# A change to a kernel

A Trainium2 kernel in raw Bass. Each change is traced through the code before it is run; then its result is given, and at the end why.

## The inputs

From the reference program:

~~~python
D_MODEL = 1024
BATCH = 1
SEQ = 512
DEPTH = 2
N_A_LAYERS = DEPTH // 2
N_B_LAYERS = DEPTH - N_A_LAYERS
HEAD_DIM = 64
SB_HEADS = D_MODEL // HEAD_DIM
NSA_HEADS = D_MODEL // HEAD_DIM
NSA_KV_GROUPS = 4
NSA_HPG = NSA_HEADS // NSA_KV_GROUPS
CMP_LEN = 32
CMP_STRIDE = 16
CMP_HIDDEN = 256
SEL_LEN = 64
SEL_TOPK = 16
WINDOW = 512
D_FF = 4 * D_MODEL
ROPE_THETA = 500000.0
ROT_DIM = HEAD_DIM // 4
Q_BLOCK = 128
NORM_EPS = 1e-5
NEG = -1e30
FORCED_SCORE = 1e6
DEPTH_2 = 1
MIX_WIDTH = D_MODEL
SWA_Q_HEADS = 8
SWA_KV_HEADS = 2
SWA_GROUP = SWA_Q_HEADS // SWA_KV_HEADS
WINDOW_2 = 128
BLOCK = 128
DIFF_HEADS = 4
DIFF_VDIM = 2 * HEAD_DIM
SWA_Q_COLS = SWA_Q_HEADS * HEAD_DIM
SWA_KV_COLS = SWA_KV_HEADS * HEAD_DIM
DIFF_QK_COLS = DIFF_HEADS * 2 * HEAD_DIM
DIFF_V_COLS = DIFF_HEADS * DIFF_VDIM
IN_COLS = SWA_Q_COLS + 2 * SWA_KV_COLS + 2 * DIFF_QK_COLS + DIFF_V_COLS
SWA_OUT = SWA_Q_HEADS * HEAD_DIM
DIFF_OUT = DIFF_HEADS * DIFF_VDIM
MEM_LEN = 256
CROSS_HEADS = 4
def setup_inputs(seed=0):
    out = dict(first_inputs(seed))
    for name, value in second_inputs(seed + 1).items():
        if name != "x":
            out[name + "_2"] = value
    return out
def setup_inputs(seed=0):
    import zlib
    import numpy as np
    out = dict(_drawn_inputs(seed))
    spreads = {}
    factors = {'kv_norm': 8.0,
     'nsa_gate_b': 4.53,
     'g_mix_2': 4.641,
     'sinks_2': 8.0,
     'lambda_q1_2': 6.379,
     'lambda_k1_2': 4.569,
     'lambda_k2_2': 4.039,
     'g_diff_2': 5.433,
     'g_cross_2': 8.0,
     'g_mem_2': 8.0,
     'g_mlp_2': 10.011,
     'g_final_2': 8.33}
    for name, (base, spread) in spreads.items():
        noise = np.random.default_rng([zlib.crc32(name.encode()), seed]).standard_normal(out[name].shape)
        drawn = base * np.exp(spread * noise) if base else spread * noise
        out[name] = __import__('jax').numpy.asarray(drawn.astype(out[name].dtype))
    for name, factor in factors.items():
        out[name] = (out[name] * factor).astype(out[name].dtype)
    return out
~~~

## The kernel

This version passes the check below. Parts that the changes do not touch are left out, as marked.

~~~python
import concourse.bass as bass
from concourse import mybir
from concourse.alu_op_type import AluOpType as ALU
from contextlib import ExitStack
import numpy as np
F32 = mybir.dt.float32
F32R = mybir.dt.float32r
I32 = mybir.dt.int32
ACT = mybir.ActivationFunctionType
AXL = mybir.AxisListType
P = 128
S = 512
D = 1024
KT = D // P
QT = S // P
MEM = 256
HD = 64
# ... lines 18 to 20 left out
NCP = 32
# ... lines 22 to 46 left out
def build_program(nc, dram, out):
    b = FIRST
    with ExitStack() as ctx:
# ... lines 50 to 59 left out
        KB = 1024
# ... lines 61 to 70 left out
        AOFF = base[0]
        base[0] += 48 * KB
        NOFF = base[0]
# ... lines 74 to 77 left out
        k_cmp = place("k_cmp", [P, 4, 2, NCP])
        v_cmp = place("v_cmp", [P, 4, HD])
        gates = place("gates", [P, QT, 48])
        pcmp = place("pcmp", [P, S])
# ... lines 82 to 85 left out
        m_cmp = place("m_cmp", [P, QT, NCP])
        ident = place("ident", [P, P])
# ... lines 88 to 130 left out
        q_plain = place("q_plain", [P, KT, S], at=AOFF)
# ... lines 132 to 135 left out
        cmpT = place("cmpT", [P, 2, S], at=NOFF + KB)
# ... lines 137 to 176 left out
        ps = ctx.enter_context(nc.psum_tensor("ps", [P, 8, S], F32))
# ... lines 178 to 203 left out
        n_s, n_mx, n_nm, n_p, n_rc, n_pn, n_pv, n_ohi, n_olo = (sem("n_" + n) for n in (
            "s", "mx", "nm", "p", "rc", "pn", "pv", "ohi", "olo"))
        n_t, n_c0, n_c1 = sem("n_t"), sem("n_c0"), sem("n_c1")
# ... lines 207 to 257 left out
        def scalar_tile(act, name, t, squares=True, splits=True, final=None):
# ... lines 259 to 265 left out
            for src, n, g, hi, lo in k["splits"] if splits else []:
                act.activation(hi[:, t, 0:n], src[:, t, :], ACT.Copy, scale=1.0 if g is None else g[:, t:t + 1]).then_inc(hhi_ready, 1)
# ... lines 268 to 273 left out
        def vector_tile(dve, name, t, squares=True, splits=True):
# ... lines 275 to 284 left out
            for p, (src, n, g, into) in enumerate(k["squares"] if squares else []):
                dve.wait_ge(sq_ready, k["s0"] + m * t + p + 1)
                if t > 0 and not (k["parts"] == "columns" and t == KT - 1):
                    wait(dve, acc_ready, k["a0"] + m * (t - 1) + p)
                    dve.tensor_tensor(into[:, 0:n], into[:, 0:n], square_of(name, t, p)[:, 0:n], ALU.add).then_inc(acc_ready, 1)
            if squares and k["parts"] == "double" and t == KT - 1:
                dve.wait_ge(acc_ready, k["a1"] - 1)
                dve.scalar_tensor_tensor(out=acc2, in0=acc, scalar=EPS, in1=acc2, op0=ALU.mult, op1=ALU.add).then_inc(acc_ready, 1)
        def scalar_memory(act, first, n):
            for t in range(first, first + n):
                act.wait_ge(mem_landed, 16)
                act.activation(m_hi[:, t, :], mem[:, t, :], ACT.Copy, scale=g_of("mem")[:, t:t + 1]).then_inc(mem_hi, 1)
                wait(act, mem_added, t - 1)
                act.activation((macc if t == 0 else msq)[:, :], mem[:, t, :], ACT.Square).then_inc(mem_squared, 1)
        def vector_memory(dve, first, n):
            for t in range(first, first + n):
# ... lines 301 to 304 left out
                if t > 0:
                    wait(dve, mem_added, t - 1)
                    dve.tensor_tensor(macc[:, :], macc[:, :], msq[:, :], ALU.add).then_inc(mem_added, 1)
# ... lines 308 to 349 left out
        def vector_root(dve, name):
# ... lines 351 to 355 left out
            if k["parts"] != "T":
                n = 2 if k["parts"] == "memory" else QT
# ... lines 358 to 416 left out
        def gained_parts(blk):
# ... lines 418 to 421 left out
            return [(BLK * k, HD if blk == GATE else BLK, g[:, k:k + 1]) for k in range(KT)]
# ... lines 423 to 426 left out
        def scalar_split(act, blk, par, half):
            act.wait_ge(raw_landed[par], 16 * half + 16)
            wait(act, tile_done, 2 * blk - 2)
            if is_gained(blk):
                parts = gained_parts(blk)
                for i, (at, n, g) in enumerate(parts):
                    ins = act.activation(of_block(w_hi, par, at, n), of_block(w_raw, par, at, n), ACT.Copy, scale=g)
# ... lines 434 to 437 left out
            act.activation(w_hi[:, par, :, :], w_raw[:, par, :, :], ACT.Copy).then_inc(hi_ready, 1)
# ... lines 439 to 465 left out
        def part_of_first(c):
            return slice(2 * c, 2 * c + 2)
        def scalar_first(act):
            for c in range(4):
                act.wait_ge(*((w_landed[c], 16) if c < 3 else (raw_landed[0], 16)))
                act.activation(w_hi[:, 0, part_of_first(c), :], w_raw[:, 0, part_of_first(c), :],
                               ACT.Copy).then_inc(wf_hi if c < 3 else hi_ready, 1)
# ... lines 473 to 487 left out
        def tensor_first(pe):
            pe.wait_ge(tile_free, 2)
            for k in range(KT):
# ... lines 491 to 493 left out
                for j in (0, 1):
                    w = slice(j * P, j * P + P)
# ... lines 496 to 498 left out
        def tensor_block_T(pe, blk, par, r_hi, r_lo, n, ready=None, tiles=(0, 1), root=None, order=tuple(range(KT)), last=None, inner=None,
# ... lines 500 to 505 left out
            for j in tiles:
# ... lines 507 to 509 left out
                for k in order:
# ... lines 511 to 520 left out
                    w = slice(j * P, j * P + P)
# ... lines 522 to 527 left out
            for j in tiles if late else ():
                for k in behind:
                    if j == 0:
                        wait(pe, *(ready(k) if callable(ready) else (ready[0], ready[1] + ready[2] * k + 1)))
                    w = slice(j * P, j * P + P)
# ... lines 533 to 625 left out
        def vector_residual(dve, name):
            first = NORMS[name]["first"]
            for q in range(4):
                next_split(dve, "vector", first, 0, q)
                for j in (0, 1):
                    t = 2 * q + j
                    dve.wait_ge(tile_done, 2 * first + t + 1)
                    dve.tensor_tensor(x[:, t, :], ps[:, 2 * ((first + q) % 2) + j, :], x[:, t, :], ALU.add).then_inc(tile_free, 1)
# ... lines 634 to 643 left out
        def to_N(dve, dst):
            def evacuate(i, u, j, bank):
                return dve.tensor_tensor(dst[:, 2 * j:2 * j + 2, span(BLK * (2 * i + u), BLK)],
                                         ps[:, bank, :].rearrange("p (a b) -> p a b", a=2),
                                         rcol[:, 2 * j:2 * j + 2].unsqueeze(2).broadcast_to([P, 2, BLK]), ALU.mult)
# ... lines 649 to 747 left out
        def scalar_mlp(act, m, name, following):
            first = b["mlp%d" % m]
            def hidden(slot):
# ... lines 751 to 759 left out
                act.activation(o_hi[:, t:t + 2, :], hid_buf[:, :, :], ACT.Copy).then_inc(hid_hi, 1)
            def plain_quarters(slot):
# ... lines 762 to 765 left out
                act.activation(w_hi[:, par, 4:8, :], w_raw[:, par, 4:8, :], ACT.Copy).then_inc(plain_high, 1)
                act.activation(quarter(0, 0, w_hi[:, par, :, :]), quarter(0, 0, w_raw[:, par, :, :]), ACT.Copy).then_inc(plain_high, 1)
            def sums(slot):
                n = SEVENS * m + HIDDEN[slot] - PLAIN
                act.wait_ge(sums_made, 4 * n + 3)
                act.activation(sum_hi[:, 0:3, :, :], sum_raw[:, 0:3, :, :], ACT.Copy).then_inc(sums_high, 1)
                act.wait_ge(sums_made, 4 * n + 4)
                act.activation(sum_hi[:, 3, :, :], sum_raw[:, 3, :, :], ACT.Copy).then_inc(hi_ready, 1)
            def copy_product(slot):
                n = SEVENS * m + HIDDEN[slot] - PLAIN
                act.wait_ge(product_done, n + 1)
                act.activation(first_product[:, :], ps[:, extra_bank(slot) + 1, 0:BLK], ACT.Copy).then_inc(product_copied, 1)
            def gained():
                g = NORMS[name]["splits"][0][2]
                act.wait_ge(tok_made, 4 * m + 1)
                for k in range(4):
                    ins = act.activation(tok_raw[:, 0, k, :], tok_raw[:, 0, k, :], ACT.Copy, scale=g[:, k:k + 1])
                ins.then_inc(tok_gained, 1)
            def tokens_high():
                act.wait_ge(tok_made, 4 * m + 4)
                for i in (0, 2):
                    act.activation(tok_hi[:, i:i + 2, :, :], tok_raw[:, i:i + 2, :, :], ACT.Copy).then_inc(tok_high, 1)
# ... lines 788 to 810 left out
        def vector_mlp(dve, m, name, following):
            first = b["mlp%d" % m]
            def sums_and_lows(slot):
# ... lines 814 to 819 left out
                dve.tensor_tensor(sum_raw[:, 0, :, :], quarter(1, 0, raw), quarter(1, 1, raw), ALU.add).then_inc(sums_made, 1)
# ... lines 821 to 834 left out
            def add_products(slot):
# ... lines 836 to 840 left out
                twice = lambda ap: ap.unsqueeze(1).broadcast_to([P, 2, BLK])
# ... lines 842 to 844 left out
                dve.tensor_tensor(q[:, 0:2, :], two(low), twice(first_product[:, :]), ALU.add).then_inc(product_added, 1)
                dve.wait_ge(product_added, 3 * n + 1)
                dve.tensor_tensor(q[:, 2, :], ps[:, c, BLK:2 * BLK], q[:, 1, :], ALU.add).then_inc(product_added, 1)
                dve.wait_ge(product_added, 3 * n + 2)
                dve.tensor_tensor(q[:, 1:4:2, :], twice(ps[:, c, 0:BLK]), q[:, 1:3, :], ALU.add).then_inc(product_added, 1)
                dve.wait_ge(product_added, 3 * n + 3)
                dve.tensor_tensor(q[:, 1:3, :], two(low + 1), q[:, 1:3, :], ALU.add).then_inc(tile_free, 2)
                dve.wait_ge(tile_free, 4 + 2 * blk + 2)
                dve.scalar_tensor_tensor(out=hid_buf[:, :, :], in0=hid_buf[:, :, :], scalar=0.0,
                                         in1=rstd[:, :].unsqueeze(1).broadcast_to([P, 2, S]),
# ... lines 855 to 867 left out
            def output(slot):
                blk, v = first + slot, OUTPUT[slot]
                for i in (0, 2):
                    t, bank = 4 * (v % 2) + i, output_bank(blk, slot, i)
                    dve.wait_ge(tile_done, 2 * blk + i // 2 + 1)
                    dve.tensor_tensor(x[:, t:t + 2, :], ps[:, bank:bank + 2, :], x[:, t:t + 2, :], ALU.add).then_inc(tile_free, 1)
            def late_output(t):
                dve.wait_ge(*late_done_at(m, t))
                dve.tensor_tensor(x[:, t, :], ps[:, late_bank(first, t), :], x[:, t, :],
                                  ALU.add).then_inc(late_free_at(m, t)[0], 2 if t in (0, 4, 7) else 1)
# ... lines 878 to 932 left out
        def half_at(h, n):
            return S * h + HD * n if n < 8 else 2 * S + P * h + HD * (n - 8)
        def turn_half(pe, h, at, tile):
            rows, to = slice(HD * h, HD * h + HD), flat[:, 4 * S + at:4 * S + at + HD]
            mm = pe.transpose(to, tile[rows, :], ident[rows, rows])
            return mm
        def both_halves(turned, n):
            first, halves = (turned[:, 0:2 * S], 0) if n < 8 else (turned[:, 2 * S:10 * P], 8)
            return first.rearrange("p (a b) -> p a b", a=2)[:, :, HD * (n - halves):HD * (n - halves) + HD]
# ... lines 942 to 956 left out
        def tensor_sb(pe):
            def scores(k):
                p = k // 2
                for i in (0, 1):
# ... lines 961 to 963 left out
                    for e in (0, 1):
                        r = slice(HD * e, HD * e + HD)
# ... lines 966 to 968 left out
            def turn(k):
                pe.wait_ge(k_scan, k + 1)
                wait(pe, k_c, k)
                for h, n in TURN_ORDER:
# ... lines 973 to 976 left out
                    mm = turn_half(pe, h, half_at(h, n), left_of(k)[:, n // 5, at:at + P])
# ... lines 978 to 980 left out
            def values(k):
# ... lines 982 to 985 left out
                for n, (j, t) in enumerate(BLOCKS[k % 2]):
                    for e in (0, 1):
                        mm = pe.matmul(by_halves(ps[HD * e:HD * e + HD, 7, P * t:P * t + P]), v_sb[:, j, P * p + HD * e:P * p + HD * e + HD],
# ... lines 989 to 1011 left out
        def scalar_sb(act):
            def beta(k):
                wait(act, k_t, k - 2)
                for i in (0, 1):
# ... lines 1016 to 1018 left out
                    act.activation(left_of(k)[:, :, at:at + w], ps[:, bank:bank + 2, 0:w], ACT.Sigmoid,
                                   scale=-HD ** -0.5).then_inc(k_left, 1)
            def copy(k):
                act.wait_ge(k_t, k + 1)
                wait(act, k_pv, k - 1)
                act.activation(leftT[:, k % 2, :, :].rearrange("p a b -> p (a b)"), flat[:, 4 * S:4 * S + 10 * P],
                               ACT.Copy, bias=-1.0).then_inc(k_c, 1)
            def high(k):
                if k >= 0 and k % 2:
                    act.wait_ge(k_pv, k + 1)
                    act.activation(o_hi[:, k // 2, :], ps[:, 7, :], ACT.Copy).then_inc(k_hi, 1)
# ... lines 1030 to 1038 left out
        def scalar_steps(act, first):
            for t in (first, first + 1):
                act.wait_ge(k_step, t + 1)
                act.activation(o_hi[:, t, :], step_raw[:, t, :], ACT.Copy, scale=g_of("mix0")[:, t:t + 1]).then_inc(k_shi, 1)
# ... lines 1043 to 1089 left out
        def tensor_cross(pe):
            def scores(h):
                wait(pe, c_p, h)
                pe.wait_ge(inputs_low, inputs_done(h, "q"))
                for t in range(QT):
                    for kc in range(2):
                        rows = slice(P * t, P * t + P)
# ... lines 1097 to 1100 left out
            def turn(h):
# ... lines 1102 to 1104 left out
                for j in range(2):
                    for t in range(QT):
                        mm = pe.transpose(ps[:, TURN_BANK + j, P * t:P * t + P], x_probs[:, h % 2, t, P * j:P * j + P], ident[:, :])
                mm.then_inc(c_t, 1)
            def values(h):
# ... lines 1110 to 1117 left out
                for mt in range(2):
                    for j in range(2):
                        if h < SPLIT_VALUES:
                            cols = slice(P * mt, P * mt + P)
# ... lines 1122 to 1145 left out
        def scalar_cross(act):
            def expo(h):
                act.wait_ge(c_nm, h + 1)
                wait(act, c_t, h - 1)
                for t in range(QT):
# ... lines 1151 to 1153 left out
            def copy(h):
                act.wait_ge(c_t, h + 1)
                wait(act, c_pv, h - 1)
                if h < SPLIT_VALUES:
                    act.activation(x_turned_hi[:, h % 2, :, :], ps[:, TURN_BANK:TURN_BANK + 2, :], ACT.Copy).then_inc(c_c0, 1)
                    return
                act.activation(x_probsT[:, h % 2, 0, :], ps[:, TURN_BANK, :], ACT.Copy).then_inc(c_c0, 1)
            def high_inputs(h):
                act.wait_ge(tile_free, 4 + 2 * b["cq"])
                act.activation(mk_hi[:, 2 * h:2 * h + 2, :], mk_raw[:, h, 0:2, :], ACT.Copy).then_inc(inputs_high, 1)
                act.wait_ge(tile_free, 4 + 2 * (b["cq"] + h + 1))
                for kc in range(2):
                    ins = act.activation(q_hi[:, 2 * h + kc, :], q_raw[:, 2 * h + kc, :], ACT.Copy)
                ins.then_inc(inputs_high, 1)
                if h < SPLIT_VALUES:
                    act.activation(v_hi(h), c_v[:, :, MEM * h:MEM * h + MEM], ACT.Copy).then_inc(inputs_high, 1)
# ... lines 1170 to 1172 left out
            def high(h):
                act.wait_ge(c_pv, h + 1)
                for mt in range(2):
                    ins = act.activation(o_hi[:, 2 * h + mt, :], ps[:, VALUE_BANK[h] + mt, :], ACT.Copy)
# ... lines 1177 to 1193 left out
        def vector_cross(dve):
            def largest(h):
                dve.wait_ge(c_s, h + 1)
                dve.tensor_reduce(x_max[:, h, :], flat[:, S * SCORE_BANK:S * SCORE_BANK + QT * MEM].rearrange("p (a b) -> p a b", a=QT),
# ... lines 1198 to 1251 left out
        def pool_cross(pool):
            for h in range(HEADS):
                pool.wait_ge(c_rc, h + 1)
                for t in range(QT):
# ... lines 1256 to 1282 left out
        def diff_rows(c):
            return slice(HD * c, HD * c + HD)
        def tensor_mixed(pe):
# ... lines 1286 to 1311 left out
            def turn(n):
# ... lines 1313 to 1318 left out
                if n < ND:
                    for m, (j, t) in enumerate(blocks(n)):
                        at = block_at(n, j, t)
                        mm = pe.transpose(flat[:, 4 * S + P * m:4 * S + P * m + P], weights_of(n)[:, 0, at:at + P], ident[:, :])
                else:
                    for e in (0, 1):
                        for m, (j, t) in enumerate(blocks(n)):
                            at = block_at(n, j, t)
                            for h in (0, 1):
                                mm = turn_half(pe, h, S * h + HD * (e * len(blocks(n)) + m), weights_of(n)[:, e, at:at + P])
                mm.then_inc(f_t, 1)
            def values(n):
# ... lines 1331 to 1339 left out
                else:
# ... lines 1341 to 1346 left out
                    for m, (j, t) in enumerate(blocks(n)):
                        for e in (0, 1):
                            mm = pe.matmul(by_halves(ps[HD * e:HD * e + HD, 6 + p % 2, P * t:P * t + P]),
                                           va[:, j, HD * (p // 2):HD * (p // 2) + HD], both_halves(turned, e * len(blocks(n)) + m),
                                           start=(n % 2 == 0 and m == 0), stop=(n % 2 == 1 and m == 3))
                mm.then_inc(f_pv, 1)
            def turn_diff(i):
                pe.wait_ge(f_mx, 2 * NF - 4)
                wait(pe, d_lo, 2 * i)
                for h in (2 * i, 2 * i + 1):
                    pe.wait_ge(d_scaled, h + 1)
                    for t in range(QT):
                        mm = pe.transpose(ps[:, 2 + h % 2, P * t:P * t + P], od[:, h, P * t:P * t + P], ident[:, :])
# ... lines 1360 to 1389 left out
        def scalar_mixed(act):
# ... lines 1391 to 1401 left out
            def copy(n):
# ... lines 1403 to 1405 left out
                act.activation(f_probsT[:, n % 2, :, :].rearrange("p a b -> p (a b)")[:, 0:w], flat[:, 4 * S:4 * S + w],
                               ACT.Copy).then_inc(f_c0, 1)
            def high(n):
                if n >= ND and n % 2:
                    p = n // 2 - 4
                    act.wait_ge(f_pv, n + 1)
                    act.activation(o_hi[:, p, :], ps[:, 6 + p % 2, :], ACT.Copy).then_inc(f_hi, 1)
# ... lines 1413 to 1417 left out
            def high_diff(i):
                for h in (2 * i, 2 * i + 1):
                    act.wait_ge(d_turned, i + 1)
                    act.activation(o_hi[:, 4 + h, :], ps[:, 2 + h % 2, :], ACT.Copy, scale=gdiff[:, 0:1]).then_inc(d_hi, 1)
            def value_copy(act):
                act.wait_ge(va_turned, 1)
                act.activation(va[:, :, :].rearrange("p a b -> p (a b)"), ps[:, 7, :], ACT.Copy).then_inc(va_ready, 1)
# ... lines 1425 to 1443 left out
        def vector_mixed(dve):
            def largest(n):
                wait(dve, f_t, n - 3)
                for i in (0, 1):
# ... lines 1448 to 1451 left out
                    for e in (0, 1):
                        lowest = BIG if n < ND else nsink[:, 2 * (n // 2 - 4) + e:2 * (n // 2 - 4) + e + 1]
                        ins = dve.tensor_tensor_reduce(weights_of(n)[:, e, at:at + w], ps[:, bank(n, i, e), off:off + w], mask, -HD ** -0.5, lowest,
                                                       ALU.add, ALU.min, f_min[:, n % 4, e, i:i + 1])
# ... lines 1456 to 1459 left out
            def combine(n):
# ... lines 1461 to 1463 left out
                for i in (0, 1):
                    t, at, k0, w = part(n, i)
                    ins = dve.scalar_tensor_tensor(out=weights_of(n)[:, 0, at:at + w], in0=weights_of(n)[:, 0, at:at + w],
                                                   scalar=f_rcp[:, n % 4, 0, i:i + 1], in1=weights_of(n)[:, 1, at:at + w],
                                                   op0=ALU.mult, op1=ALU.add)
# ... lines 1469 to 1476 left out
            def output(n):
                if n % 2 == 0:
                    return
                if n < ND:
# ... lines 1481 to 1483 left out
                    if h == 3:
                        dve.wait_ge(d_od, 4)
                        for t in range(QT):
                            tile = od[:, h, P * t:P * t + P]
                            ins = dve.tensor_tensor_reduce(d_sq[:, P * t:P * t + P], tile, tile, 1.0, 0.0, ALU.mult, ALU.add,
# ... lines 1489 to 1494 left out
            def sums(h):
                dve.wait_ge(d_squared, h + 1)
                dve.tensor_reduce(d_sum[:, h, :], d_sq[:, :].rearrange("p (a b) -> p a b", a=QT), AXL.X,
                                  ALU.add).then_inc(d_summed, 1)
            def scale_diff(i):
                if i == 0:
                    dve.wait_ge(d_rstd, 1)
                for h in (2 * i, 2 * i + 1):
                    tiles = od[:, h, :].rearrange("p (a b) -> p a b", a=QT)
                    dve.tensor_tensor(tiles, tiles, d_sum[:, h, :].unsqueeze(2).broadcast_to([P, QT, P]),
# ... lines 1505 to 1545 left out
        def pool_mixed(pool):
# ... lines 1547 to 1554 left out
            for n in range(NF):
# ... lines 1556 to 1558 left out
                if n >= ND:
                    for i in (0, 1):
                        t, at, k0, w = part(n, i)
                        both = weights_of(n)[:, :, at:at + w]
                        ins = pool.tensor_tensor(both, both, f_rcp[:, n % 4, :, i].unsqueeze(2).broadcast_to([P, 2, w]), ALU.mult)
# ... lines 1564 to 1580 left out
            units.insert(2 if g == 0 else 0, (g, None, 0, 0))
            NSA += units
        NU = len(NSA)
        CMP_AT = [NSA.index((g, None, 0, 0)) for g in range(GROUPS)]
        TURN_AT = {4 + 3 * i: 6 + i for i in range(6)}
        EARLY_N = 2
        LAST_OF = {p: max(n for n in range(NU) if NSA[n][1] == p) for p in range(2 * GROUPS)}
        n_keys = (k_slc, k_win)
        def probs_of(n):
            return n_early[:, n, :, :] if n < EARLY_N else n_probs[:, n % 4, :, :]
        def score_at(n, i, e):
            return (4 if n < EARLY_N else 0) + 2 * i + e
        def n_heads(n):
            return sum(NSA[m][1] is not None for m in range(n))
        def tensor_nsa(pe):
            def scores(n):
                g, p, half, br = NSA[n]
                if p is None:
                    wait(pe, n_mx, 2 * n)
                    if g == 0:
# ... lines 1601 to 1609 stand in the diff
                    pe.wait_ge(t_turned, 5 + p)
                for i in (0, 1):
                    t, at, w = segment(half, i)
                    wait(pe, n_mx, 2 * (n - 1) + i + 1)
                    for e in (0, 1):
                        r = slice(HD * e, HD * e + HD)
                        mm = pe.matmul(ps[:, score_at(n, i, e), 0:w], q_rot[r, p, P * t:P * t + P], n_keys[br][r, g, 0:w],
                                       start=True, stop=True)
                    mm.then_inc(n_s, 1)
            def turn(n):
                g, p, half, br = NSA[n]
                pe.wait_ge(n_pn, n + 1)
                if n == 0:
                    pe.wait_ge(n_mx, 2 * EARLY_N)
                wait(pe, n_c0, n)
# ... lines 1625 to 1631 stand in the diff
                        at = segment(half, TILES[half].index(t))[1] + P * j
                        if (h, m) == FIRST_OF_SHARED:
                            pe.wait_ge(n_upper, n_heads(n) + 1)
                        mm = turn_half(pe, h, half_at(h, m), probs_of(n)[:, m // 5, at:at + P])
                        if (h, m) == LAST_OF_SHARED:
                            mm.then_inc(n_upper, 1)
                mm.then_inc(n_t, 1)
            def values(n):
                g, p, half, br = NSA[n]
                if p is None:
                    return
                rows = lambda e: slice(HD * e, HD * e + HD)
                if half + br == 0:
                    wait(pe, n_olo, p)
                pe.wait_ge(n_c0, n + 1)
                pe.wait_ge(n_c1, n_heads(n) + 1)
                if half + br == 2:
                    pe.wait_ge(n_c0, CMP_AT[g] + 1)
                    for e in (0, 1):
                        hh = 2 * (p % 2) + e
                        r = slice(NCP * hh, NCP * hh + NCP)
                        pe.matmul(ps[rows(e), 7, :], v_cmp[r, g, :], cmpT[r, g % 2, :], start=False, stop=False)
                for m, (j, t) in enumerate(BLOCKS[half]):
                    for e in (0, 1):
                        mm = pe.matmul(by_halves(ps[rows(e), 7, P * t:P * t + P]), v_kv[:, j, BLK * br + HD * g:BLK * br + HD * g + HD],
# ... lines 1657 to 1664 left out
            def rest():
# ... lines 1666 to 1676 left out
                pe.wait_ge(n_mx, 2 * NU)
# ... lines 1678 to 1684 left out
                values(NU - 2)
                values(NU - 1)
            return first_scores, lambda: scores(1), rest, {1: second, 4: third, 7: fourth}
        def scalar_nsa(act):
            def expo(n):
                g, p, half, br = NSA[n]
                if p is None:
                    act.wait_ge(n_nm, g + 1)
                    act.activation(pcmp[:, :], pcmp[:, :], ACT.Exp, scale=HD ** -0.5).then_inc(n_p, 1)
                    return
                act.wait_ge(n_mx, 2 * n + 2)
                for i in (0, 1):
                    t, at, w = segment(half, i)
                    for e in (0, 1):
                        ins = act.activation(probs_of(n)[:, e, at:at + w], probs_of(n)[:, e, at:at + w], ACT.Exp, scale=-1.0,
                                             bias=n_min[:, n % 4, e, i:i + 1], accum_out=n_sum[:, n % 4, e, i:i + 1])
                ins.then_inc(n_p, 1)
            def copy(n):
                g, p, half, br = NSA[n]
                act.wait_ge(n_t, n + 1)
# ... lines 1705 to 1711 stand in the diff
                               flat[:, 5 * S:4 * S + 10 * P], ACT.Copy).then_inc(n_c0, 1)
            def high(n):
                p = NSA[n][1]
                if p is not None and LAST_OF[p] == n:
                    act.wait_ge(n_pv, n_heads(n) + 1)
                    act.activation(o_hi[:, p, :], ps[:, 7, :], ACT.Copy).then_inc(n_ohi, 1)
            for m in range(NU + 5):
                if 1 <= m < NU + 1:
                    expo(m - 1)
                if 5 <= m < NU + 5:
                    high(m - 5)
                if m == 2:
                    copy(0)
                if 4 <= m < NU + 3:
                    copy(m - 3)
                if m == 3:
                    scalar_turn(act, 11)
        rows_of = lambda ap: ap.rearrange("p (a b) -> p a b", b=NCP)
        cmp4 = lambda ap: ap.rearrange("p (a b) -> p a b", a=QT)
        over_rows = lambda k: cstat[:, k, :].unsqueeze(2).broadcast_to([P, 16, NCP])
        def vector_nsa(dve):
            def largest(n):
                g, p, half, br = NSA[n]
# ... lines 1735 to 1743 stand in the diff
                    dve.tensor_tensor(rows_of(pcmp[:, :]), rows_of(pcmp[:, :]), over_rows(0), ALU.subtract).then_inc(n_nm, 1)
                    return
                wait(dve, n_t, n - 3)
                for i in (0, 1):
                    t, at, w = segment(half, i)
                    dve.wait_ge(n_s, 2 * n + i + 1)
                    for e in (0, 1):
                        ins = dve.tensor_tensor_reduce(probs_of(n)[:, e, at:at + w], ps[:, score_at(n, i, e), 0:w], m_causal[:, S - w:S],
                                                       -HD ** -0.5, BIG, ALU.add, ALU.min, n_min[:, n % 4, e, i:i + 1])
                    ins.then_inc(n_mx, 1)
            def inverse(n):
                g, p, t, br = NSA[n]
                dve.wait_ge(n_p, n + 1)
                if p is None:
                    dve.tensor_reduce(cstat[:, 1, :], rows_of(pcmp[:, :]), AXL.X, ALU.add).then_inc(cs_sum, 1)
                    dve.tensor_tensor(cmp4(cstat[:, 2, :]), gates[:, :, 4 * g:4 * g + 4],
                                      anyv[:, :].unsqueeze(2).broadcast_to([P, QT, 4]), ALU.mult).then_inc(cs_gate, 1)
                    dve.wait_ge(cs_sum, 2 * g + 1)
                    dve.reciprocal(cstat[:, 1, :], cstat[:, 1, :]).then_inc(cs_sum, 1)
# ... lines 1763 to 1798 left out
        def pool_nsa(pool):
# ... lines 1800 to 1809 left out
            for n in range(NU):
                g, p, half, br = NSA[n]
                pool.wait_ge(n_rc, n + 1)
                if p is None:
                    pool.tensor_tensor(rows_of(pcmp[:, :]), rows_of(pcmp[:, :]), over_rows(3), ALU.mult).then_inc(n_pn, 1)
# ... lines 1815 to 1818 left out
        def turned_rows(r):
            if r < 4:
                return kv_nat[:, 4 + r, :], kv_nat[:, 4 + r, :]
            return q_plain[:, r - 4, :], q_rot[:, r - 4, :]
# ... lines 1823 to 1830 left out
        def scalar_turn(act, r):
# ... lines 1832 to 1835 left out
            for to, at, sign in HALVES:
                ins = act.activation(swap_of(r)[to:to + 32, :], src[at:at + 32, :], ACT.Copy, scale=sign)
# ... lines 1838 to 1844 left out
        def vector_turned_sum(dve, r):
# ... lines 1846 to 1848 left out
            dve.tensor_tensor(dst, dst, swap_of(r), ALU.add).then_inc(t_turned, 1)
# ... lines 1850 to 1853 left out
        def scalar_swap(act, first, n):
            for k in range(first, first + n):
                act.wait_ge(tile_free, 4 + 2 * b["in"] + k + 1)
                wait(act, r_turned, k - 7)
                for to, at, sign in HALVES:
                    ins = act.activation(swapped[to:to + 32, k % 8, :], inp[at:at + 32, k, :], ACT.Copy, scale=sign)
# ... lines 1860 to 1867 left out
        def pool_turn(pool, first, n):
            for k in range(first, first + n):
# ... lines 1870 to 1873 left out
                pool.tensor_tensor(inp[:, k, :], inp[:, k, :], swapped[:, k % 8, :], ALU.add).then_inc(r_turned, 1)
        TC = 4 * NCMP
        SQUEEZE_BANK = (2, 0)
        def tensor_compress(pe, c, half):
# ... lines 1878 to 1881 left out
            for k in range(KT):
                r = slice((16 * c + 8 * half + k) * TC, (16 * c + 8 * half + k + 1) * TC)
# ... lines 1884 to 1886 left out
        def tensor_turn_hidden(pe):
            pe.wait_ge(cgel, 4)
            for m in range(4):
                mm = pe.transpose(ps[:, 6, TC * m:TC * m + TC], cwork[0:TC, P * m:P * m + P], ident[0:TC, 0:TC])
            mm.then_inc(cturned, 1)
        def tensor_compressed(pe):
            pe.wait_ge(cgel, 5)
            pe.wait_ge(tile_free, 4 + 2 * QUERIES[2] + 2)
            for rows in (slice(0, HD), slice(HD, P)):
                for m in range(2):
                    pe.matmul(ps[rows, 2, 0:TC], w2c[:, 0, m, :], cact[:, m, :], start=(m == 0), stop=(m == 1))
            for g in range(4):
                for m in range(2):
                    mm = pe.matmul(ps[:, 3, HD * g:HD * g + HD], cval[:, m, g, :, :].rearrange("p a b -> p (a b)"),
# ... lines 1901 to 1904 left out
        def pool_compress(pool):
            pool.wait_ge(tile_free, 4 + 2 * (b["kv"] + 2))
            pool.memset(k_cmp[:, :, :, :], 0.0).then_inc(half_ready, 1)
            pool.memset(e_cmp[:, :, :, S - 1:S], 0.0).then_inc(half_ready, 1)
            pool.wait_ge(half_ready, 2)
            for c in range(2):
                for g in range(4):
                    src = kv_nat[HD * (g % 2):HD * (g % 2) + HD, 2 * c + g // 2, :]
                    pool.dma_start(e_cmp[0:HD, c, g, :], src).then_inc(shifted, 16)
                    pool.dma_start(e_cmp[HD:P, c, g, 0:S - 1], src[:, 1:S]).then_inc(shifted, 16)
            pool.wait_ge(shifted, 256)
            for c in range(2):
                wait(pool, b_split, c)
                for g in range(4):
                    e = e_cmp[:, c, g, 0:16 * 32].rearrange("p (n j l) -> p j n l", j=8, l=2)
                    for half in range(2):
                        n = slice(half, half + NCMP)
                        pool.tensor_tensor(b_raw[:, 8 * half:8 * half + 8, g, :], e[:, :, n, 0],
                                           cpos[:, c, 8 * half:8 * half + 8].unsqueeze(2).broadcast_to([P, 8, NCMP]),
                                           ALU.add).then_inc(b_added, 1)
            pool.wait_ge(t_turned, 4)
            pool.wait_ge(b_split, 2)
            for dst, t0 in ((k_slc, 4), (k_win, 6)):
                for g in range(4):
                    for half in range(2):
                        pool.dma_start(dst[HD * half:HD * half + HD, g, :],
                                       kv_nat[HD * (g % 2):HD * (g % 2) + HD, t0 + g // 2, :]).then_inc(dup_k, 16)
        raw_rows = b_raw[:, :, :, :].rearrange("p a b c -> p (a b c)")
        def scalar_rows(c):
            def high(act):
                act.wait_ge(b_added, 8 * (c + 1))
                act.wait_ge(tile_done, 2 * KEYS)
                act.activation(bh[:, 16 * TC * c:16 * TC * (c + 1)], raw_rows, ACT.Copy).then_inc(b_hi, 1)
# ... lines 1938 to 1948 left out
        def vector_gelu_argument(dve):
# ... lines 1950 to 1952 left out
            dve.tensor_scalar(hw, hw, 0.044715, 1.0, ALU.mult, ALU.add).then_inc(cgel, 1)
# ... lines 1954 to 1962 left out
        def vector_turned(dve):
            dve.memset(cval[:, :, :, :, NCMP:NCP], 0.0)
            dve.wait_ge(cturned, 1)
            dve.tensor_copy(cact[:, :, :], ps[:, 6, 0:2 * TC].rearrange("p (m n) -> p m n", m=2))
            for m in range(2):
                four = ps[:, 6, TC * (2 + m):TC * (3 + m)].rearrange("p (g n) -> p g n", g=4).unsqueeze(2).broadcast_to([P, 4, 4, NCMP])
                ins = dve.tensor_copy(cval[:, m, :, :, 0:NCMP], four)
            ins.then_inc(cgel, 1)
        def vector_compressed(dve):
            dve.wait_ge(ccmp, 1)
            for e in (0, 1):
                r = slice(HD * e, HD * e + HD)
                dve.tensor_copy(k_cmp[r, :, e, 0:NCMP], ps[r, 2, 0:TC].rearrange("p (g n) -> p g n", g=4)).then_inc(ccmp_done, 1)
            dve.tensor_copy(v_cmp[:, :, :], ps[:, 3, 0:4 * HD].rearrange("p (g n) -> p g n", g=4)).then_inc(ccmp_done, 1)
        def vector_trig(dve, table):
# ... lines 1978 to 1987 left out
            for shift, add, dst in [((0.0, 0.0, sinT), (0.25, TWO_PI / 4, cosT))[table]]:
                link(dve.tensor_scalar(n, ang, 1.0 / TWO_PI, shift, ALU.mult, ALU.add))
                link(dve.tensor_scalar(n, n, MAGIC, None, ALU.add))
                link(dve.tensor_scalar(n, n, -MAGIC, None, ALU.add))
                link(dve.scalar_tensor_tensor(out=dst[:, :], in0=n, scalar=-TP1, in1=ang, op0=ALU.mult, op1=ALU.add))
                link(dve.scalar_tensor_tensor(out=dst[:, :], in0=n, scalar=-TP2, in1=dst[:, :], op0=ALU.mult, op1=ALU.add))
                link(dve.scalar_tensor_tensor(out=dst[:, :], in0=n, scalar=-TP3, in1=dst[:, :], op0=ALU.mult, op1=ALU.add))
                link(dve.tensor_scalar(dst[:, :], dst[:, :], add, PI_SAFE, ALU.add, ALU.min))
# ... lines 1996 to 2001 left out
        CONSTS = [("m_stick", m_stick), ("m_causal", m_causal), ("m_swa", m_swa), ("m_cmp", m_cmp), ("ident", ident),
# ... lines 2003 to 2005 left out
        def full(t):
            return t[tuple(slice(None) for _ in t.shape)]
        def vector_consts(dve):
            dve.wait_ge(const_landed, 16 * len(CONSTS))
            for k in range(2):
                dve.tensor_tensor_reduce(lamp[:, :], lamw[:, 2 * k, :], lamw[:, 2 * k + 1, :], 1.0, 0.0, ALU.mult, ALU.add,
# ... lines 2012 to 2016 left out
            dve.tensor_scalar(neglam[:, :], lams[:, 4:5], -LAM_INIT, None, ALU.add).then_inc(lam_s, 1)
# ... lines 2018 to 2026 left out
        def tensor_gate_block(pe):
# ... lines 2028 to 2030 left out
            for k in range(KT):
                if k == KT // 2:
                    pe.wait_ge(split_ready, GATE + 1)
                mm = three(pe, ps[0:HD, 2 * par, :], w_hi[:, par, k, 0:HD], w_lo[:, par, k, 0:HD], h_hi[:, k, :], h_lo[:, k, :],
                           k == 0, k == KT - 1)
            mm.then_inc(tile_done, 2)
        def tensor_gates(pe):
            pe.wait_ge(tile_free, 4 + 2 * GATE + 2)
            for t in range(QT):
                mm = pe.transpose(ps[:, GATE_BANK, P * t:P * t + HD], gates_T[:, P * t:P * t + P], ident[0:HD, 0:HD])
            mm.then_inc(gates_turned, 1)
        def vector_gates(dve):
            gb = gate_b[:, :].unsqueeze(1).broadcast_to([P, QT, 48])
            turned = ps[:, GATE_BANK, :].rearrange("p (a b) -> p a b", a=QT)[:, :, 0:48]
            dve.wait_ge(gates_turned, 1)
            dve.tensor_tensor(gates[:, :, :], turned, gb, ALU.add).then_inc(gsum, 1)
# ... lines 2047 to 2077 left out
        def _(pool):
# ... lines 2079 to 2087 left out
            for k in range(2):
                for half in range(2):
                    pool.dma_start(ka_dup[HD * half:HD * half + HD, k, :], inp[HD * k:HD * k + HD, 12, :]).then_inc(dup_a, 16)
# ... lines 2091 to 2097 left out
        def _(pe):
# ... lines 2099 to 2141 left out
            for t in range(QT):
                mm = pe.transpose(ps[:, 7, P * t:P * t + P], va_T[:, P * t:P * t + P], ident[:, :])
# ... lines 2144 to 2231 left out
        def _(dve):
# ... lines 2233 to 2264 left out
            def queries(q, tiles=(0, 1)):
                for j in tiles:
                    dve.wait_ge(tile_done, 2 * QUERIES[q] + j + 1)
                    to_T(dve, q_plain)(0, q, j, 2 * (QUERIES[q] % 2) + j).then_inc(tile_free, 1)
# ... lines 2269 to 2276 left out
            for j, bank in enumerate((0, 6)):
                dve.wait_ge(tile_done, 2 * VALUES[1] + j + 1)
                dve.tensor_tensor(v_kv[:, 2 * j:2 * j + 2, :], ps[:, bank:bank + 2, :],
                                  rcol[:, 2 * j:2 * j + 2].unsqueeze(2).broadcast_to([P, 2, S]), ALU.mult).then_inc(tile_free, 1)
# ... lines 2281 to 2284 left out
            dve.tensor_tensor(gates_T[:, :], ps[0:HD, 2 * (GATE % 2), :], rstd[0:HD, :], ALU.mult).then_inc(tile_free, 2)
# ... lines 2286 to 2331 left out
            def wide_values(j):
                dve.wait_ge(tile_done, 2 * blk + j + 1)
                dve.tensor_tensor(vd[:, 2 * j:2 * j + 2, :], ps[:, 2 * j:2 * j + 2, :],
                                  rcol[:, 2 * j:2 * j + 2].unsqueeze(2).broadcast_to([P, 2, S]), ALU.mult).then_inc(tile_free, 1)
# ... lines 2336 to 2374 left out
HEAD_ORDER = np.concatenate([np.arange(0, 8), np.arange(16, 40), np.arange(8, 16), np.arange(40, HD)])
def head_order(w):
    return w.reshape(w.shape[0], -1, HD)[:, :, HEAD_ORDER].reshape(w.shape)
def constants():
# ... lines 2379 to 2387 left out
    t = P * np.arange(QT)[None, :, None] + np.arange(P)[:, None, None]
    n = np.arange(NCP)[None, None, :]
    c["m_cmp"] = np.where((16 * n + 31 <= t) & (n < NCMP), f(0), f(NEG)).astype(f)
    c["anyv"] = (t[:, :, 0] >= 31).astype(f)
    c["ident"] = np.eye(P, dtype=f)
# ... lines 2393 to 2399 left out
    inv2 = (f(10000.0) ** (-np.arange(0, HD, 2, dtype=f) / f(HD))).astype(f)
# ... lines 2401 to 2406 left out
def layout(i):
# ... lines 2408 to 2426 left out
    rows = lambda a: np.ascontiguousarray(np.broadcast_to(a, (P,) + a.shape))
    lam = np.stack([i["lambda_q1_2"][0], i["lambda_k1_2"][0], i["lambda_q2_2"][0], i["lambda_k2_2"][0]])
    w2c = i["cmp_w2"].reshape(2, 2, P, HD).transpose(2, 0, 1, 3).copy()
# ... lines 2430 to 2450 left out
~~~

## The check

Each version is built for the chip and then run in the instruction-level simulator with its race detector on. The run must end, and the outputs must be finite and agree with the reference within bounds. A version can fail by a data race, a semaphore race, a deadlock, NaN or inf, wrong values, a read of memory that it has not written, or a refusal by the build. The simulator fills memory that was never written with NaN and refuses most reads of bytes that still belong to an earlier tile. The race detector takes semaphore waits and drains, with what follows from them, as order. Queue order serves between TensorE's matmuls and transposes, except in the row-tile case below; on another engine it does not order a compute instruction's write after an earlier compute instruction's read, whatever the distance. It also counts as data races, when nothing orders them, two engines on one PSUM bank and 32-partition quadrant, reads included; two matmuls from different row tiles of one tiling mode into one bank and quadrant; and two Pool instructions in which different Q7 cores both read or both write the same 16 partitions, the cores being counted from each operand's start partition. A wait on an engine's compute instruction covers its earlier compute instructions. Most reads of SBUF or PSUM bytes last written under another tensor's name are refused, padding included.

## Change 1, to the kernel above

~~~diff
--- before.py
+++ after.py
@@ -1601,9 +1601,11 @@
                         pe.wait_ge(ccmp_done, 3)
                     for t in range(QT):
                         for i in (0, 1):
-                            at = 4 * NCP * t + 2 * NCP * i
-                            mm = pe.matmul(ps[:, 0, at:at + 2 * NCP], q_plain[:, 2 * g + i, P * t:P * t + P],
-                                           k_cmp[:, g, :, :].rearrange("p a b -> p (a b)"), start=True, stop=True)
+                            at = 2 * NCP * t + NCP * i
+                            for e in (0, 1):
+                                r = slice(HD * e, HD * e + HD)
+                                mm = pe.matmul(ps[:, e, at:at + NCP], q_plain[r, 2 * g + i, P * t:P * t + P], k_cmp[r, g, e, :],
+                                               start=True, stop=True)
                     mm.then_inc(n_s, 2)
                     return
                 if half + br == 0:
@@ -1625,7 +1627,8 @@
                 wait(pe, n_c1, n_heads(n))
                 if p is None:
                     for t in range(QT):
-                        mm = pe.transpose(ps[:, 4, P * t:P * t + P], pcmp[:, P * t:P * t + P], ident[:, :])
+                        for h in (0, 1):
+                            mm = turn_half(pe, h, S * h + HD * t, pcmp[:, P * t:P * t + P])
                 else:
                     for h, m in TURN_ORDER:
                         j, t = BLOCKS[half][m % 5]
@@ -1705,7 +1708,8 @@
                 if p is None:
                     wait(act, n_pv, n_heads(CMP_AT[g - 1]) if g > 1 else 0)
                     act.wait_ge(t_turned, 6)
-                    act.activation(cmpT[:, g % 2, :], ps[:, 4, :], ACT.Copy).then_inc(n_c0, 1)
+                    act.activation(cmpT[:, g % 2, :].rearrange("p (t a c) -> p a t c", a=2, c=HD),
+                                   ps[:, 4:6, 0:QT * HD].rearrange("p a (t c) -> p a t c", c=HD), ACT.Copy).then_inc(n_c0, 1)
                     return
                 wait(act, n_pv, n_heads(n) - 1)
                 act.activation(n_probsT[:, n % 2, :, :].rearrange("p a b -> p (a b)")[:, S:10 * P],
@@ -1735,9 +1739,10 @@
                 if p is None:
                     dve.wait_ge(n_s, 2 * n + 2)
                     wait(dve, n_t, CMP_AT[g - 1] + 1 if g else 0)
-                    heads = lambda ap: ap.rearrange("p (t h n) -> p t h n", t=QT, h=4)
-                    dve.tensor_tensor(heads(pcmp[:, :]), heads(ps[:, 0, :]), m_cmp[:, :, :].unsqueeze(2).broadcast_to([P, QT, 4, NCP]),
-                                      ALU.add).then_inc(n_mx, 2)
+                    heads = pcmp[:, :].rearrange("p (t i e n) -> p t i e n", t=QT, i=2, e=2)
+                    for e in (0, 1):
+                        dve.tensor_tensor(heads[:, :, :, e, :], ps[:, e, 0:S // 2].rearrange("p (t i n) -> p t i n", t=QT, i=2),
+                                          m_cmp[:, :, :].unsqueeze(2).broadcast_to([P, QT, 2, NCP]), ALU.add).then_inc(n_mx, 1)
                     dve.wait_ge(n_mx, 2 * n + 2)
                     dve.tensor_reduce(cstat[:, 0, :], rows_of(pcmp[:, :]), AXL.X, ALU.max).then_inc(cs_max, 1)
                     dve.wait_ge(cs_max, g + 1)
~~~

### Trace

1. The hunks in order.
 - Hunk 1: the compressed `scores` become two K=64 matmuls into `ps[:, 0]` and `ps[:, 1]`, 32 columns each, instead of one K=128 matmul into bank 0.
 - Hunk 2: the `pcmp` transpose becomes two `turn_half` calls, into banks 4 and 5.
 - Hunk 3: the ScalarE copy reads `ps[:, 4:6, 0:256]` and writes a rearranged `cmpT`.
 - Hunk 4: the mask add becomes two VectorE instructions, one per bank, each with `.then_inc(n_mx, 1)` in place of a single increment of 2.

2. Hunk 1, values and indices. `at = 64*t + 32*i`: t=0,i=0 gives 0; t=2,i=1 gives 160; t=3,i=1 gives 224, ending at 256. Each bank holds 256 columns, well inside 512. `vector_compressed` writes `k_cmp[r, :, e, 0:NCMP]` on exactly the rows r of e, and the memset covers columns to 32, so `k_cmp[r, g, e, :]` is written. The products dropped were with the zero half, so the sums agree.

3. Hunk 1, row tiles. Do two row tiles meet in a bank? e=0 uses rows 0 to 63 and bank 0; e=1 uses rows 64 to 127 and bank 1. The following units use `score_at` = 2*i + e with the same row slice, so bank 1 again belongs to e=1. This closes: the Trainium skill's PSUM page makes different row tiles in one bank a collision, and here each has its own bank.

4. Hunk 1, earlier readers of bank 1. `units.insert(2 if g == 0 else 0, ...)` puts the first compressed unit at n=2. The PE passes `wait(pe, n_mx, 2 * n)`, which is 4, and `ccmp_done` 3 before it writes. Units 0 and 1 used banks 4 to 7. For a later compressed unit n, `n_mx` at 2n means `largest(n-1)` has finished reading banks 0 to 3. Projection evacuations queued on VectorE before the counted instructions are covered with them. The exact queue placement is in lines left out; no printed line contradicts it.

5. Hunk 2. `turn_half` writes `flat[:, 4*S + at : +64]` with at = 512*h + 64*t: h=0,t=0 is bank 4 column 0; h=1,t=3 is bank 5 columns 192 to 255. Input `tile[rows, :]` is 64 by 128, the identity slice is the matching 64 by 64 block, and the output is 128 by 64: legal. Is bank 5 still being read? ScalarE reads `flat[:, 5*S:4*S + 10*P]` for pair units; `wait(pe, n_c0, n)` holds the turn until all n earlier copies are complete, and `wait(pe, n_c1, n_heads(n))` does the same for the other copy. The next unit's turn waits for `n_c0` n+1, hence for the new copy.

6. Hunk 3. The source is partition, a (bank), t, c; the destination position is 128*t + 64*a + c. Query 64*a + c of tile t was transposed into bank 4+a, column 64*t + c. For t=3, a=1, c=63 the destination is 511, matching source bank 5 column 255. All 512 columns are written. Shapes are [128, 2, 4, 64] on both sides, and ScalarE may read PSUM. Closed.

7. Hunk 4, values. `heads[:, :, :, e, :]` places t, i at 128*t + 64*i + 32*e, so the old `pcmp` layout (head 2*i + e) is kept. The mask broadcast is [128, 4, 2, 32]. The two writes are disjoint, and the later reduce waits for `n_mx` 2n+2, so it sees both. Totals still rise by 2 per unit, so `n_mx` 2*NU at the end is reached.

8. Hunk 4, the intermediate count. Formerly `n_mx` stepped from 2n to 2n+2 at once. Now e=0 sets 2n+1 while e=1 may still be reading bank 1. Does any consumer accept 2n+1? In `scores` of the next unit:
 `wait(pe, n_mx, 2 * (n - 1) + i + 1)` and then, for e in (0, 1), `ps[:, score_at(n, i, e), 0:w]`.
 For unit 3, i=0 the wait is 2*2 + 0 + 1 = 5, and the writes go to banks 0 and 1. After unit 2's e=0 instruction, `n_mx` is 4 + 1 = 5. The wait passes. The PE writes bank 0, which is free, and then bank 1, which VectorE's e=1 add is still to read or is reading.

9. Does another wait on the PE queue cover it? The printed neighbours are `t_turned` at 5+p, unrelated to this add, and only for `half + br == 0`. Between the two score calls the order of `turn` and `values` lies partly in lines left out of `rest`. The compressed unit's own turn needs `n_pn` n+1, far down its own softmax, so that is no candidate before the next scores in a pipelined loop. ACT's printed loop runs `expo(m - 1)` beside `copy(m - 3)`, which shows turns trailing scores by several units; waits for those older units concern older VectorE work, though a hidden VectorE order could in principle place some of it after the add. The half-step wait on i only serves a PE that arrives before `largest(n-1)` has completed, which is this situation.

10. The same place recurs. With nine units per group, the later compressed units are n = 9, 18 and 27. For unit 10, i=0 the wait is 19; unit 9's first add raises 18 to 19, with bank 1's add outstanding. For i=1 the wait is 20, which covers both adds, but that guards banks 2 and 3 only. VectorE queue order says nothing to the PE of the add queued after the counted one, and the skill's PSUM page states that a TensorE write and a VectorE read on one bank and quadrant collide without arbitration.

11. Weighing. Indices, layouts, the transposes and the `cmpT` copy close. The fault met first is the unordered overwrite of bank 1 by the next unit's i=0 scores, admitted by an `n_mx` count that now means only half of the mask add. An order-based detector should report it whatever the timing, unless an unprinted wait happens to cover it. The forecast is a data race on PSUM bank 1.

Verdict before the run: it fails with a data race (chance of passing: 8 in 100).

### Result

The version failed with a data race.

~~~text
PsumBankConflict: PSUM bank conflict (core 0): PE WRITE(ps) and the earlier DVE READ(ps) both use PSUM bank 1, partitions 0-31, and nothing orders them: the earlier instruction is DVE instruction #565 and engine PE is only synchronized with DVE instructions through #564.
Prior Instruction I-16257 : DVE TensorTensor out=[dt.float32@pcmp_63_set+32:[[512, 128], [64, 8], [1, 32]]] in=[dt.float32@ps_set+512:[[4096, 128], [1, 256]], dt.float32@m_cmp_68_set:[[128, 128], [32, 4], [0, 2], [1, 32]]] op=AluOpType.add  update:S[n_mx]++1
Current Instruction I-5035 :  PE Matmult out=[dt.float32@ps_set+512:[[4096, 128], [1, 384]]] in=[dt.float32@k_slc_115_set+131072:[[2048, 64], [1, 384]], dt.float32@q_rot_118_set+262400:[[4096, 64], [1, 128]]] start_tensor_calc=True stop_tensor_calc=True tile_size=(64, 128) tile_position=(64, 0)  update:S[n_s]++1
~~~

## Trying a fix

Step 8 found it: DVE #565 is the e=1 mask add, while PE is synchronized only through #564, the e=0 add whose increment makes `n_mx` 5. The message's `ps` offset 512 is bank 1, and its `q_rot` and `k_slc` offsets give p=0, t=2, g=0, i=0. A repair must publish neither half before both adds finish.

~~~diff
--- before.py
+++ after.py
@@ -1742,6 +1742,7 @@
                     heads = pcmp[:, :].rearrange("p (t i e n) -> p t i e n", t=QT, i=2, e=2)
                     for e in (0, 1):
-                        dve.tensor_tensor(heads[:, :, :, e, :], ps[:, e, 0:S // 2].rearrange("p (t i n) -> p t i n", t=QT, i=2),
-                                          m_cmp[:, :, :].unsqueeze(2).broadcast_to([P, QT, 2, NCP]), ALU.add).then_inc(n_mx, 1)
+                        ins = dve.tensor_tensor(heads[:, :, :, e, :], ps[:, e, 0:S // 2].rearrange("p (t i n) -> p t i n", t=QT, i=2),
+                                                m_cmp[:, :, :].unsqueeze(2).broadcast_to([P, QT, 2, NCP]), ALU.add)
+                    ins.then_inc(n_mx, 2)
                     dve.wait_ge(n_mx, 2 * n + 2)
                     dve.tensor_reduce(cstat[:, 0, :], rows_of(pcmp[:, :]), AXL.X, ALU.max).then_inc(cs_max, 1)
~~~

The e=1 add alone now raises `n_mx` by 2, so the next unit's wait at 2n+1 can pass only after both bank reads. A wait on that add also covers the e=0 add for the `cstat` reduce. Totals are unchanged. The remaining risk is a fault hidden behind the first, in the bank 5 transposes or the rearranged `cmpT` copy; their printed waits and indices close, so passing is likely. Chance of passing: 90 in 100.

The patched version passed the check.

The pass confirms that counting both adds on the e=1 instruction removes the race in the simulator; the patched version was not run on a chip. The patch cures the fault and keeps all four hunks. It gives up only an early write of bank 0 between the two adds. "A repair must publish neither half" is too strong: a PE wait for 2n+2 before the bank 1 write that follows each compressed unit n (6 before unit 3's) would also serve. The i=0 in the fix also comes from bank 1 through `score_at`, 2*i + e.

## Why change 1 failed

The check counts two engines on one PSUM bank and quadrant as a data race, and the Trainium skill's PSUM page agrees: a TensorE write and a VectorE read there collide. Before the change, one add carried `.then_inc(n_mx, 2)` and read only bank 0, so no count in between was ever published. A run on a chip could go wrong whenever the two overlap (not run).

The trace in hindsight. Step 8 decided it, and it holds. Step 9 left open whether an unprinted wait covers the e=1 add; the result settles that none does. Steps 4 and 9 rested partly on left-out queue placement, and step 10's nine units per group is inferred, since the building of `units` is not printed. The patched version's pass supports the closures of steps 2, 3, 5, 6 and 7 in the simulator, and their lines stand unchanged there, except that step 7's two increments of 1 become one of 2.

To carry over. When one instruction that raised a semaphore by 2 is split into two that raise it by 1, look for every wait on the value in between and check which buffers or PSUM banks it then releases.
